# A change to a kernel

A Trainium2 kernel in raw Bass. Each change is traced through the code before it is run; then its result is given, and at the end why.

## The inputs

From the reference program:

~~~python
D_MODEL = 1024
BATCH = 1
SEQ = 1024
DEPTH = 2
DEC_BATCH = 8
DEC_SEQ = 16
PAST_LEN = 512
CHUNK = 64
HEAD_DIM = 64
D_MIX = D_MODEL
H_M = 4
GROUP_HEADS = (D_MIX // HEAD_DIM - H_M) // 3
H_A = GROUP_HEADS
H_B = GROUP_HEADS
H_C = GROUP_HEADS
W_A = H_A * HEAD_DIM
W_B = H_B * HEAD_DIM
W_C = H_C * HEAD_DIM
W_M = H_M * HEAD_DIM
ROT_DIM = HEAD_DIM // 4
ROPE_THETA = 500000.0
H_IDX = 4
D_IDX = HEAD_DIM
TOPK_MAX = 256
Q_BLOCK = 128
BAND_CHUNKS = 8
BAND = BAND_CHUNKS * CHUNK
REL_CLIP = 128
N_MEM = 256
EPS = 1e-6
F32 = jnp.float32
IN_SPLITS = (('a_q', W_A), ('a_k', HEAD_DIM), ('a_v', HEAD_DIM), ('a_qi', H_IDX * D_IDX), ('a_ki', D_IDX),
             ('a_wi', H_IDX), ('a_g', W_A),
             ('b_q', W_B), ('b_k', W_B), ('b_v', W_B), ('b_f', H_B), ('b_g', W_B),
             ('c_q', W_C), ('c_k', W_C), ('c_v', W_C), ('c_g', W_C),
             ('m_q', W_M), ('m_g', W_M))
D_IN = sum(size for _, size in IN_SPLITS)
def setup_inputs(seed: int = 0) -> dict:
    key = jax.random.key(seed)
    ks = jax.random.split(key, 24)
    nrm = lambda k, shape, s=1.0: s * jax.random.normal(k, shape, F32)
    c_keep = min(BAND, PAST_LEN)
    return {
        'x_prompt': nrm(ks[0], (BATCH, SEQ, D_MODEL)),
        'x_sample': nrm(ks[1], (DEC_BATCH, DEC_SEQ, D_MODEL)),
        'cache_a_k': nrm(ks[2], (DEPTH, DEC_BATCH, PAST_LEN, HEAD_DIM)),
        'cache_a_v': nrm(ks[3], (DEPTH, DEC_BATCH, PAST_LEN, HEAD_DIM)),
        'cache_a_kidx': nrm(ks[4], (DEPTH, DEC_BATCH, PAST_LEN, D_IDX)),
        'cache_b_k': nrm(ks[5], (DEPTH, DEC_BATCH, PAST_LEN, H_B, HEAD_DIM)),
        'cache_b_v': nrm(ks[6], (DEPTH, DEC_BATCH, PAST_LEN, H_B, HEAD_DIM)),
        'cache_b_logf': jax.nn.log_sigmoid(nrm(ks[7], (DEPTH, DEC_BATCH, PAST_LEN, H_B))),
        'cache_c_k': nrm(ks[8], (DEPTH, DEC_BATCH, c_keep, H_C, HEAD_DIM)),
        'cache_c_v': nrm(ks[9], (DEPTH, DEC_BATCH, c_keep, H_C, HEAD_DIM)),
        'cache_mem_k': nrm(ks[10], (DEPTH, DEC_BATCH, N_MEM, H_M, HEAD_DIM)),
        'cache_mem_v': nrm(ks[11], (DEPTH, DEC_BATCH, N_MEM, H_M, HEAD_DIM)),
        'mem_prompt': nrm(ks[12], (BATCH, N_MEM, D_MODEL)),
        'w_in': nrm(ks[13], (DEPTH, D_MODEL, D_IN), D_MODEL ** -0.5),
        'w_out': nrm(ks[14], (DEPTH, D_MIX, D_MODEL), D_MIX ** -0.5),
        'g_norm': 1.0 + nrm(ks[15], (DEPTH, D_MODEL), 0.01),
        'b_f': nrm(ks[16], (DEPTH, H_B), 0.1),
        'c_bias': nrm(ks[17], (DEPTH, H_C, 2 * REL_CLIP + 1), 0.1),
        'g_mem': 1.0 + nrm(ks[18], (DEPTH, D_MODEL), 0.01),
        'w_mem_kv': nrm(ks[19], (DEPTH, D_MODEL, 2 * W_M), D_MODEL ** -0.5),
        'g_final': 1.0 + nrm(ks[20], (D_MODEL,), 0.01),
    }
def setup_inputs(seed=0):
    import zlib
    import numpy as np
    out = dict(_drawn_inputs(seed))
    spreads = {}
    factors = {'cache_b_logf': 3.803, 'g_norm': 5.109, 'c_bias': 8.0, 'g_mem': 5.677, 'g_final': 5.894}
    for name, (base, spread) in spreads.items():
        noise = np.random.default_rng([zlib.crc32(name.encode()), seed]).standard_normal(out[name].shape)
        drawn = base * np.exp(spread * noise) if base else spread * noise
        out[name] = __import__('jax').numpy.asarray(drawn.astype(out[name].dtype))
    for name, factor in factors.items():
        out[name] = (out[name] * factor).astype(out[name].dtype)
    return out
~~~

## The kernel

This version passes the check below. Parts that the changes do not touch are left out, as marked.

~~~python
from contextlib import ExitStack
import numpy as np
import concourse.bass as bass
from concourse import mybir
F32 = mybir.dt.float32
ALU = mybir.AluOpType
ACT = mybir.ActivationFunctionType
P = 128
D = 1024
KT = D // P
SEQ = 1024
NT = SEQ // P
ST_ = NT
TILES = list(range(NT + 1))
TOK = SEQ + P
DEPTH = 2
NORMS = NT + 1 + 2
R, STEPS = 8, 16
PAIRS = R // 2
PAST = 512
H, HD = 4, 64
W = H * HD
MEM = 256
TOPK_P = min(256, SEQ // 4)
TOPK_S = min(256, (PAST + STEPS) // 4)
ROT = 8
EPS = 1e-6
NEG = -1.0e30
TAKEN = -3.0e38
SKEYS = PAST + P
CHUNKS = ["A1", "mm", "B1", "B2", "C1", "C2", "M1", "A2", "O0", "O1"]
BRANCHES = "BCMA"
UNITS = {"B": ["B1", "B2"], "C": ["C1", "C2"], "M": ["M1"], "A": ["A2"]}
RING = 5
AHEAD = 2
PHASES = ["B", "C", "MA"]
LAG = 2
SPARE_UNIT = {"B1": 7.0, "C1": 7.0, "A2": 5.6}
SPARE_OTHER = 5.8
SPARE_ITEM = [0.05, 1.0]
GCOL = {"A": 0, "B": W, "C": 2 * W, "M": 3 * W}
XL = 767
C_ID, C_TRI, C_CM, C_FULL, C_CAUS, C_SELT, C_SEL, C_PM, C_HM, C_ROPE = np.cumsum(
    [0, 128, 128, 256, 224, 224, 128, 32, 4, 4]).tolist()
NCONST = C_ROPE + 9 * 16
SEL_TILES = [t for t in range(NT) if (t + 1) * P > TOPK_P]
SC_OFF = {t: sum(u + 1 for u in SEL_TILES if u < t) * P for t in SEL_TILES + [ST_]}
FILL = -TOPK_S % 8
SC_W = SC_OFF[ST_] + SKEYS + FILL
def chunk_tiles(c):
    return [0, 1] if c == "mm" else TILES
def key_tiles(br, t):
    return {"A": range(t + 1), "B": range(t + 1), "C": range(max(0, t - 4), t + 1), "M": range(2)}[br]
def attention_items(br, t):
    j = t - (NT - PAIRS if br == "A" else 0)
    return [(br, h, t) for h in range(H)] + ([(br, j, f"s{j}")] if 0 <= j < PAIRS else [])
def is_sample(item):
    return isinstance(item[2], str)
def blocks(item):
    if is_sample(item):
        return 2 if item[0] == "M" else 5
    return len(key_tiles(item[0], item[2]))
def topk_rounds():
    out = []
    pairs = list(zip(SEL_TILES[0::2], SEL_TILES[1::2]))
    for pair in pairs[:2] + [(ST_,)] + pairs[2:]:
        n = (TOPK_S + FILL if pair == (ST_,) else TOPK_P) // 8
        out += [tuple((t, i, i == n - 1) for t in pair) for i in range(n)]
    return out
def layer_order():
# ... lines 71 to 77 left out
    def select(time):
        spare[0] += time
        while rounds and spare[0] > 0:
            x = rounds.pop(0)
            o.append(("K", x))
            spare[0] -= sum(cost(t) for t, _, _ in x)
# ... lines 84 to 86 left out
        at = lambda i: pushed[i] if i >= 0 else None
# ... lines 88 to 104 left out
    def turn_last():
        if unit[0]:
            c, t = unit[0]
            o.append(("TR", c, t))
            if t == ST_ and c in ("C1", "M1"):
                o.append(("Q", (c[0], 0, "s0")))
            unit[0] = None
    def project(c, t):
        if o[-1][0] != "P" and since[0] < len(pushed):
            turn_last()
        since[0] = len(pushed)
        select(SPARE_UNIT.get(c, SPARE_OTHER))
        o.append(("P", c, t))
        turn_last()
        unit[0] = (c, t)
# ... lines 120 to 137 left out
    queue = []
    def attend(keep):
        while len(queue) > keep:
            push(queue.pop(0))
    for phase in PHASES:
        chunks = [c for br in phase for c in UNITS[br]]
        for t in [ST_] + TILES[:NT]:
# ... lines 145 to 155 left out
                if t == ST_:
                    attend(len(queue) // 2 if n == 0 else 0)
                else:
                    attend(LAG if n else (len(queue) + LAG) // 2)
            new = [attention_items(br, t) for br in phase] if t < NT else []
            while any(new):
                queue += [x.pop(0) for x in new if x]
    turn_last()
    others = [("OT", t, g) for t in TILES for g in range(2)]
    while queue or pushed[-4:] != [None] * 4:
        push(queue.pop(0) if queue else None)
        if others[0][1] < NT - 1:
            o.append(others.pop(0))
# ... lines 169 to 175 left out
    def __init__(self, sem, events, worth=lambda e: 1, credit=0):
        self.sem, self.credit, self.upto = sem, credit, {}
        n = 0
        for e in events:
            assert e not in self.upto, e
            n += worth(e)
            self.upto[e] = n
        self.layer = n
        self.list = list(events)
    def at(self, event):
        return self.credit + self.upto[event]
    def before(self, n):
        return self.credit + (self.upto[self.list[n - 1]] if n else 0)
class Units:
    def __init__(self, sem, name, aps, uses):
        n = len(aps)
        self.aps, self.slot = aps, {u: i % n for i, u in enumerate(uses)}
        self.filled = [Signal(sem(f"{name}{k}_filled"), uses[k::n]) for k in range(n)]
        self.emptied = [Signal(sem(f"{name}{k}_emptied"), uses[k::n], credit=1) for k in range(n)]
        self.index = {u: i // n for i, u in enumerate(uses)}
    def ap(self, use):
        return self.aps[self.slot[use]]
    def fill(self, use):
        return self.filled[self.slot[use]]
    def empty(self, use):
        return self.emptied[self.slot[use]]
    def free(self, use):
        return self.empty(use).before(self.index[use])
def encoder(nc, d):
    order = layer_order()
    items = [s[1] for s in order if s[0] == "S"]
    with ExitStack() as ctx:
        def sb(name, *shape):
            return ctx.enter_context(nc.sbuf_tensor(name, [P] + list(shape), F32))
        def sem(name):
            return ctx.enter_context(nc.semaphore(name))
        hT = sb("hT", KT, TOK)
        wring = sb("wring", 2, KT * 512)
        qT = sb("qT", H, TOK)
        kA = sb("kA", 2, TOK)
        kv = sb("kv", H * TOK)
        kT = kv[:, 0:2 * TOK].rearrange("p (g c) -> p g c", g=2)
        vX = kv[:, 2 * TOK:].rearrange("p (t c) -> p t c", c=W)
        gain = kv[:, 0:D]
        qTA = kv[:, :].rearrange("p (h c) -> p h c", h=H)
        vA = sb("vA", 9, HD)
        gate = sb("gate", 9, W)
        bias = sb("bias", H * 5 * P + SKEYS)
        gateA = bias[:, 0:(NT + 1) * W].rearrange("p (t c) -> p t c", c=W)
        gains = bias[:, 0:2 * D].rearrange("p (n c) -> p n c", n=2)
        halves = bias[:, 0:2 * D].rearrange("p (h c) -> p h c", h=H)
# ... lines 227 to 236 left out
        con = sb("con", NCONST + 1)
        qs = sb("qs", 2, P)
        qsA = qs[:, 0, :]
# ... lines 240 to 252 left out
        psS = ctx.enter_context(nc.psum_tensor("psS", [P, 2, 1024], F32))
        psT = ctx.enter_context(nc.psum_tensor("psT", [P, 2, 512], F32))
        psX = ctx.enter_context(nc.psum_tensor("psX", [P, 2, 512], F32))
        ident = con[:, C_ID:C_ID + P]
# ... lines 257 to 279 left out
        S = Units(sem, "scores", [psS[:, k, :] for k in range(2)], s_uses)
        T = Units(sem, "turned", [psT[:, k, :] for k in range(2)], t_uses)
        X = Units(sem, "acc", [psX[:, k, :] for k in range(2)], x_uses)
# ... lines 283 to 301 left out
        v_stored = Signal(sem("v_stored"), [u for u in [("mm", 0), ("mm", 1)] + v_units], lambda e: 16)
# ... lines 303 to 307 left out
        wmask_ready = Signal(sem("wmask_ready"), ["w"])
# ... lines 309 to 317 left out
        qs_ready = Signal(sem("qs_ready"), qs_uses)
# ... lines 319 to 326 left out
        cdmas = lambda u: 2 if u[1] == "k" and (u[0][0] == "is" or u[0][1][0] == "A") else 1
        cache_loaded = [Signal(sem(f"cache{k}_loaded"), [u for u in cache_loads if cslot[u] == k],
                               lambda u: 16 * cdmas(u)) for k in range(RING)]
        early = lambda x: x[2] < NT // 2
        b_items = [x for x in items if x[0] == "B" and not is_sample(x) and not early(x)]
        last_early = [x for x in items if x[0] == "B" and not is_sample(x) and early(x)][-1]
        zeroed = Signal(sem("queries_zeroed"), ["A"])
        halves_loaded = Signal(sem("bias_halves_loaded"), ["B"], lambda e: 16)
        pbias = [Signal(sem(f"prompt_bias{k}_loaded"), b_items[k::2], lambda e: 16) for k in range(2)]
        strips_loaded = Signal(sem("strips_loaded"), ["C"], lambda e: 16)
        sbias_loads = [("B", j) for j in range(PAIRS)] + [("C", 0)]
        sbias = Signal(sem("sample_bias_loaded"), sbias_loads, lambda e: 32)
        tmask = Signal(sem("token_mask_loaded"), ["m"], lambda e: 16)
# ... lines 340 to 360 left out
        last_prompt = {br: (br, H - 1, NT - 1) for br in BRANCHES}
        last_sample = {br: (br, PAIRS - 1, f"s{PAIRS - 1}") for br in BRANCHES}
        before = {"B": None, "C": "B", "M": "C"}
        def wait(eng, signal, event):
            eng.wait_ge(signal.sem, signal.at(event))
        def rows(ap, l, per_layer, first, n):
            return ap[bass.ds(l * per_layer + first, n), :]
        scratch = gate[:, 0:4, :].rearrange("p a b -> p (a b)")
        def queries(br):
            return qTA if br == "A" else qT
        def gates(br):
            return gateA if br == "A" else gate
        def buf(n):
            return work[:, n % 2, :]
        def turned_buf(n):
            return work[:, 2 + n % 2, :]
        n_item = {x: n for n, x in enumerate(items)}
        def next_layer(eng, name):
            eng.drain().then_inc(layer_over, 1)
            eng.wait_ge(go[name], 1)
            eng.sem_clear(go[name])
        block = ctx.enter_context(nc.Block())
        @block.sync
        def _(sp):
# ... lines 385 to 388 left out
            def load_chunk(l, c):
                n = CHUNKS.index(c)
                if n >= 2:
                    last = [s for s in order if s[0] == "P" and s[1] == CHUNKS[n - 2]][-1]
                    wait(sp, X.fill(last), last)
                sp.dma_start(wring[:, n % 2, :], rows(d["w"], l, len(CHUNKS) * P, n * P, P)
                             ).then_inc(w_loaded[n % 2].sem, 16)
# ... lines 396 to 437 left out
                def cache_upto(l, n):
                    while nxt[0] < n:
                        load_cache(l, cache_loads[nxt[0]])
                        nxt[0] += 1
# ... lines 442 to 480 left out
        def _(pe):
            pe.wait_ge(s_const, 16)
            pe.wait_ge(s_zero, 1)
            def turn(out, src):
                return pe.transpose(out, src, ident)
            with pe.Fori(0, DEPTH) as l:
                for s in order:
                    k = s[0]
                    if k == "turn":
                        n = s[1]
                        wait(pe, normed, n)
                        pe.wait_ge(S.empty(s).sem, S.free(s))
                        if n >= 2:
                            wait(pe, h_act, n - 2)
# ... lines 495 to 497 left out
                    elif k == "P":
# ... lines 499 to 504 left out
                        if c == "O0":
                            wait(pe, merged, ("OA", t))
                        pe.wait_ge(X.empty(s).sem, X.free(s))
                        w = 456 if c == "A1" else 512
                        wv = wring[:, n % 2, :].rearrange("p (k c) -> p k c", k=KT)
# ... lines 510 to 516 left out
                    elif k == "TR" and s in T.slot:
                        c, t = s[1:]
                        wait(pe, worked if c in ("A1", "A2") else staged, (c, t))
                        pe.wait_ge(T.empty(s).sem, T.free(s))
                        src = stage[:, slot_of[(c, t)], :]
                        nb = {"A1": 3, "B1": 4, "C1": 4}.get(c, 2)
                        for b in range(nb):
                            mm = turn(T.ap(s)[:, b * P:(b + 1) * P], src[:, b * P:(b + 1) * P])
                        mm.then_inc(T.fill(s).sem, 1)
                    elif k == "ip":
                        _, t, h = s
                        wait(pe, turned, ("A1", 8))
                        pe.wait_ge(S.empty(s).sem, S.free(s))
                        L = (t + 1) * P
                        for c0 in range(0, L, 512):
                            mm = pe.matmul(S.ap(s)[:, c0:min(L, c0 + 512)], qT[:, h, t * P:(t + 1) * P],
                                           kA[:, 0, c0:min(L, c0 + 512)], start=True, stop=True)
                        mm.then_inc(S.fill(s).sem, 1)
                    elif k == "wrow":
                        wait(pe, wmask_ready, "w")
                        pe.wait_ge(X.empty(s).sem, X.free(s))
                        pe.matmul(X.ap(s)[:, 0:16], con[:, C_SELT:C_SELT + P], wmask[:, :], start=True, stop=True
                                  ).then_inc(X.fill(s).sem, 1)
                    elif k == "is":
                        j = s[1]
                        wait(pe, qs_ready, s)
                        wait(pe, cache_loaded[cslot[(s, "k", None)]], (s, "k", None))
                        pe.wait_ge(S.empty(s).sem, S.free(s))
                        kc = cache[:, cslot[(s, "k", None)], :]
                        for r in range(2):
# ... lines 547 to 550 left out
                    elif k == "iw":
                        j = s[1]
                        wait(pe, relued, ("is", j))
                        wait(pe, scored, ("wrow",))
                        pe.wait_ge(S.empty(s).sem, S.free(s))
                        r = buf(n_work[("is", j)])
                        o = S.ap(s)[32 * j:32 * j + 32, :]
                        pe.matmul(o[:, 0:PAST], wsel[:, j, :], r[:, 0:PAST], start=True, stop=True)
                        pe.matmul(o[:, PAST:SKEYS], wsel[:, j, :], r[:, PAST:SKEYS], start=True, stop=True
                                  ).then_inc(S.fill(s).sem, 1)
                    elif k == "S":
                        br, h, t = s[1]
                        o = S.ap(s)
                        wait(pe, turned, ({"A": "A2", "M": "M1"}.get(br, br + "1"), ST_ if is_sample(s[1]) else t))
                        pe.wait_ge(S.empty(s).sem, S.free(s))
                        if is_sample(s[1]):
                            wait(pe, qs_ready, s)
# ... lines 568 to 592 left out
                                        pe.matmul(o[:, n:SKEYS], qs[:, g, :], kT[:, g, SEQ:TOK], start=(g == 0), stop=False)
                                    base = C_CAUS if br == "B" else C_FULL
                                    mm = pe.matmul(o[:, n:SKEYS], ident, con[:, base + 96 - 32 * j:base + 96 - 32 * j + P],
                                                   start=False, stop=True)
                            mm.then_inc(S.fill(s).sem, 1)
                        else:
                            kb = key_tiles(br, t)
                            keys = {"A": kA[:, 1, :], "B": kT[:, h // 2, :], "C": kT[:, h // 2, :], "M": mK[:, h // 2, :]}[br]
                            k0, L = kb[0] * P, len(kb) * P
                            q = queries(br)[:, h, t * P:(t + 1) * P]
                            plain = L - P if br == "B" else L
                            for c0 in range(0, plain, 512):
                                c1 = min(plain, c0 + 512)
                                mm = pe.matmul(o[:, c0:c1], q, keys[:, k0 + c0:k0 + c1], start=True, stop=True)
                            if br == "B":
                                pe.matmul(o[:, plain:L], q, keys[:, k0 + plain:k0 + L], start=True, stop=False)
                                mm = pe.matmul(o[:, plain:L], ident, con[:, C_TRI:C_TRI + P], start=False, stop=True)
                            mm.then_inc(S.fill(s).sem, 1)
                    elif k == "T":
                        wait(pe, probs, s[1])
                        p = buf(n_item[s[1]])
                        nb = blocks(s[1])
                        for g in range((nb + 3) // 4):
                            u = (s, g)
                            pe.wait_ge(T.empty(u).sem, T.free(u))
                            for b in range(4 * g, min(nb, 4 * g + 4)):
                                mm = turn(T.ap(u)[:, (b - 4 * g) * P:(b - 4 * g + 1) * P], p[:, b * P:(b + 1) * P])
                            mm.then_inc(T.fill(u).sem, 1)
                    elif k == "V":
# ... lines 622 to 624 left out
                        wait(pe, pt_act, s[1])
                        pe.wait_ge(X.empty(s).sem, X.free(s))
                        if br in "BC":
                            wait(pe, staged, (br + "2", ST_ if is_sample(s[1]) else t))
                        o = X.ap(s)
                        if is_sample(s[1]):
# ... lines 631 to 652 left out
                    elif k == "R":
                        j = s[1][1]
                        wait(pe, om_ready, s[1])
                        pe.wait_ge(X.empty(s).sem, X.free(s))
                        pe.matmul(X.ap(s)[32 * j:32 * j + 32, 0:W], con[:, C_SEL:C_SEL + 32],
                                  turned_buf(n_item[s[1]])[:, 0:W], start=True, stop=True).then_inc(X.fill(s).sem, 1)
                    elif k == "OT":
                        g = s[2]
                        wait(pe, o_loaded[g], s)
                        pe.wait_ge(T.empty(s).sem, T.free(s))
                        for b in range(3):
                            mm = turn(T.ap(s)[:, b * P:(b + 1) * P], stage[:, g, b * P:(b + 1) * P])
                        mm.then_inc(T.fill(s).sem, 1)
                    elif k == "OA":
                        t = s[1]
                        wait(pe, gated, last_sample["A"] if t == ST_ else ("A", H - 1, t))
                        pe.wait_ge(T.empty(s).sem, T.free(s))
                        for b in range(2):
                            mm = turn(T.ap(s)[:, b * P:(b + 1) * P], gateA[:, t, b * P:(b + 1) * P])
# ... lines 672 to 674 left out
        def _(act):
            def root(t, sem_, count):
                nc.scalar.activation(scratch, xs[:, t, :], ACT.Square, accum_out=final[:, 0, t:t + 1]).then_inc(sem_, 1)
                act.wait_ge(sem_, count)
                return nc.scalar.activation(final[:, 1, t:t + 1], final[:, 0, t:t + 1], ACT.Sqrt,
                                            scale=1.0 / D, bias=con[:, NCONST:NCONST + 1])
# ... lines 681 to 685 left out
            with act.Fori(0, DEPTH) as l:
                for s in order:
                    k = s[0]
                    if k == "norm" and s[1] >= AHEAD:
# ... lines 690 to 692 left out
                        else:
                            wait(act, mem_loaded[n - NT - 1], n)
                        src = xs[:, n, :] if n <= ST_ else work[:, n % 4, :]
                        nc.scalar.activation(scratch, src, ACT.Square, accum_out=rstd[:, 0, n:n + 1]
# ... lines 697 to 716 left out
                    elif k == "P" and s[1][0] != "O":
# ... lines 718 to 740 left out
                        else:
# ... lines 742 to 744 left out
                            elif c == "A2":
                                wait(act, logits, last_prompt["C"])
                            elif t == ST_:
                                wait(act, X.fill(("P", "mm", 1)), ("P", "mm", 1))
                                act.wait_ge(v_stored.sem, v_stored.at(("mm", 1)))
                            if c == "C2" and t in (ST_, 0):
                                use = ("V", (last_sample if t == ST_ else last_prompt)["B"])
                                wait(act, X.fill(use), use)
                                wait(act, v_stored, ("B2", NT - 1))
                            if c in ("B2", "C2"):
                                nc.scalar.copy(vX[:, t, :], x[:, 0:W])
                            else:
                                nc.scalar.copy(sg[:, 0:W], x[:, 0:W])
                            nc.scalar.activation(sg[:, W:2 * W], x[:, W:2 * W], ACT.Tanh, scale=0.5)
                            nc.scalar.mul(gates(c[0])[:, t, :], x[:, W:2 * W], 0.5).then_inc(X.empty(s).sem, 1)
                        act.drain().then_inc(staged.sem, 1)
                    elif k == "TR" and s in T.slot:
                        c, t = s[1:]
                        wait(act, T.fill(s), s)
                        if c == "A2" and t == ST_:
                            wait(act, zeroed, "A")
                        if c in ("B1", "C1", "M1") and t in (ST_, 0):
                            prev = before[c[0]]
                            use = ("is", PAIRS - 1) if not prev else ("S", (last_sample if t == ST_ else last_prompt)[prev])
                            wait(act, S.fill(use), use)
                            if t == ST_:
                                wait(act, qs_ready, use)
                        tp = T.ap(s)
                        cols = slice(t * P, (t + 1) * P)
                        if c == "mm":
                            nc.scalar.copy(mK[:, :, cols], tp[:, 0:W].rearrange("p (g c) -> p g c", g=2)
                                           ).then_inc(T.empty(s).sem, 1)
                        else:
                            for hp in range(2):
                                half = slice(64 * hp, 64 * hp + 64)
                                last = nc.scalar.mul(queries("A" if c == "A2" else "B")[half, hp:H:2, cols],
                                                     tp[half, 0:W].rearrange("p (g c) -> p g c", g=2), HD ** -0.5)
                            if c in ("B1", "C1"):
                                last = nc.scalar.copy(kT[:, :, cols], tp[:, W:2 * W].rearrange("p (g c) -> p g c", g=2))
                            if c == "A1":
                                for src in range(2):
                                    for dst in range(2):
                                        last = nc.scalar.copy(kA[64 * dst:64 * dst + 64, src, cols],
                                                              tp[64 * src:64 * src + 64, W:W + P])
                            last.then_inc(T.empty(s).sem, 1)
                        act.drain().then_inc(turned.sem, 1)
                    elif k == "F":
# ... lines 792 to 795 left out
                    elif k in ("ip", "is"):
                        n = n_work[s]
                        L = (s[1] + 1) * P if k == "ip" else SKEYS
# ... lines 799 to 809 left out
                    elif k == "S":
                        x_ = s[1]
                        L = blocks(x_) * P
# ... lines 813 to 845 left out
                        act.drain().then_inc(merged.sem, 1)
                next_layer(act, "scalar")
            root(ST_, s_summed, AHEAD + 1).then_inc(s_last, 1)
        @block.vector
        def _(dve):
            v = nc.vector
            v.memset(qT[:, :, :], 0.0)
            v.memset(qs[:, :, :], 0.0)
            v.memset(credit[:, :], 0.0).then_inc(s_zero, 1)
            dve.wait_ge(s_zero, 1)
            dve.wait_ge(s_const, 16)
            def rotate(sg, heads, t):
                a = sg[:, 0:heads * HD].rearrange("p (h d) -> p h d", h=heads)
                x1, x2 = a[:, :, 0:ROT], a[:, :, ROT:2 * ROT]
# ... lines 860 to 871 left out
            with dve.Fori(0, DEPTH) as l:
# ... lines 873 to 875 left out
                for s in order:
                    k = s[0]
                    if k == "norm":
# ... lines 879 to 892 left out
                        v.scalar_tensor_tensor(out=work[:, n % 4, :], in0=src, scalar=rstd[:, 2, n:n + 1],
                                               in1=gain if n <= ST_ else gains[:, 1, :], op0=ALU.mult, op1=ALU.mult).then_inc(normed.sem, 1)
                    elif k == "turn":
                        n = s[1]
# ... lines 897 to 900 left out
                        else:
                            dst = gate[:, :, :].rearrange("p a b -> p (a b)")[:, 4 * MEM:8 * MEM].rearrange(
                                "p (k c) -> p k c", k=4)[:, :, (n - 9) * P:(n - 8) * P]
                        v.tensor_copy(dst, src).then_inc(S.empty(s).sem, 1)
                        dve.drain().then_inc(h_dve.sem, 1)
                    elif k == "P" and (s[1], s[2]) in worked.upto:
# ... lines 907 to 940 left out
                    elif k == "ip":
                        _, t, h = s
                        L = (t + 1) * P
# ... lines 944 to 991 left out
                    elif k == "K":
                        rows_ = []
                        for t, i, end in s[1]:
                            L = SKEYS + FILL if t == ST_ else (t + 1) * P
# ... lines 996 to 1006 left out
                    elif k == "S":
# ... lines 1008 to 1010 left out
                        L = blocks(x_) * P
# ... lines 1012 to 1065 left out
                    elif k == "V":
# ... lines 1067 to 1074 left out
                        if is_sample(x_):
# ... lines 1076 to 1078 left out
                            v.scalar_tensor_tensor(out=turned_buf(n)[:, 0:W].rearrange("p (h d) -> p h d", h=H), in0=o, scalar=ri,
                                                   in1=con[:, C_HM:C_HM + 4].unsqueeze(2).to_broadcast([P, H, HD]),
                                                   op0=ALU.mult, op1=ALU.mult).then_inc(X.empty(s).sem, 1)
                            dve.drain().then_inc(om_ready.sem, 1)
                        else:
# ... lines 1084 to 1087 left out
                    elif k == "R":
# ... lines 1089 to 1091 left out
                        ga = gates(s[1][0])[r0, ST_, :]
                        v.tensor_tensor(ga, X.ap(s)[r0, 0:W], ga, ALU.mult).then_inc(X.empty(s).sem, 1)
                        dve.drain().then_inc(gated.sem, 1)
                next_layer(dve, "vector")
            v.reciprocal(final[:, 0, 0:NT], final[:, 1, 0:NT])
            dve.drain()
            for t in TILES:
# ... lines 1099 to 1102 left out
                v.scalar_tensor_tensor(out=xs[:, t, :], in0=xs[:, t, :], scalar=final[:, 0, t:t + 1],
                                       in1=gain, op0=ALU.mult, op1=ALU.mult).then_inc(fin_done, 1)
        @block.gpsimd
        def _(pool):
# ... lines 1107 to 1110 left out
            pool.wait_ge(s_const, 16)
            def store(dst, src, sem_, **kw):
                pool.dma_start(dst, src, **kw).then_inc(sem_, 16)
            with pool.Fori(0, DEPTH) as l:
                def out_rows(name, t):
                    if t == ST_:
                        return rows(d["s" + name], l, P, 0, P)
                    return rows(d["p" + name], l, SEQ, t * P, P)
# ... lines 1119 to 1130 left out
                            pool.dma_start(d["xr"][h * P:(h + 1) * P, :], d["xl"][h:h + 1, :].to_broadcast([P, XL])
                                           ).then_inc(lines_sem, 16)
                def prompt_bias(m):
                    _, h, t = b_items[m]
                    L = (t + 1) * P
                    pool.dma_start(gains[:, m % 2, 0:L], d["fp"][h:h + 1, 0:L].to_broadcast([P, L])).then_inc(pbias[m % 2].sem, 16)
                def sample_bias(br, j):
                    for r in range(2):
                        if br == "B":
                            src = bass.AP(d["fs"].tensor, (2 * j + r) * SKEYS, [[R * SKEYS, H], [0, STEPS], [1, SKEYS]])
                        else:
                            src = bass.AP(d["xr"].tensor, P - 1, [[P * XL, H], [XL - 1, STEPS], [1, PAST + STEPS]])
                        pool.dma_start(sbias_[64 * r:64 * r + 64, 0:src.shape[-1]], src).then_inc(sbias.sem, 16)
                for s in order:
                    k = s[0]
                    if k == "P" and s[1][0] != "O":
                        c, t = s[1:]
                        sg = stage[:, slot_of[(c, t)], :]
                        done = stored[slot_of[(c, t)]].sem
                        if (c, t) == ("A2", ST_):
                            use = ("V", last_prompt["C"])
                            wait(pool, X.fill(use), use)
                            wait(pool, v_stored, ("C2", NT - 1))
                            pool.drain()
                            g.memset(qTA[64:128, 0:H:2, :], 0.0)
                            pool.drain()
                            g.memset(qTA[0:64, 1:H:2, :], 0.0)
                            pool.drain().then_inc(zeroed.sem, 1)
                        if (c, t) == ("B2", ST_):
                            wait(pool, normed, NORMS - 1)
                            wait(pool, f_dma, "out")
                            src = bass.AP(d["fp"].tensor, 0, [[0, P], [SEQ, H], [1, SEQ // 2]])
                            pool.dma_start(halves, src).then_inc(halves_loaded.sem, 16)
                            sample_bias("B", 0)
# ... lines 1165 to 1168 left out
                        elif c == "A1":
# ... lines 1170 to 1175 left out
                            if t == ST_:
                                for j in range(PAIRS):
                                    last = g.tensor_scalar(wmask[:, 4 * j:4 * j + 4], wi[:, ST_, :], con[:, C_PM + j:C_PM + j + 1],
                                                           None, ALU.mult)
                                last.then_inc(wmask_ready.sem, 1)
                        elif c in ("B1", "C1"):
                            if c == "B1" or t >= 4:
# ... lines 1183 to 1218 left out
                    elif k == "Q" and s[1] in range(PAIRS):
                        j = s[1]
                        if j == 0:
                            wait(pool, turned, ("A1", 8))
                        else:
                            wait(pool, S.fill(("is", j - 1)), ("is", j - 1))
                        last = g.tensor_copy(qsA[:, :].rearrange("p (r h i) -> p r h i", r=2, h=H),
                                             qT[:, :, SEQ + 32 * j:SEQ + 32 * j + 32].rearrange("p h (r i) -> p r h i", r=2))
                        last.then_inc(qs_ready.sem, 1)
                    elif k == "Q":
                        x_ = s[1]
                        br, j, t = x_
                        if j == 0:
                            wait(pool, turned, ({"A": "A2", "M": "M1"}.get(br, br + "1"), ST_))
                        prs = [y for y in items[:n_item[x_]] if is_sample(y)]
                        if prs:
                            wait(pool, S.fill(("S", prs[-1])), ("S", prs[-1]))
                        src = queries(br)[:, :, SEQ + 32 * j:SEQ + 32 * j + 32].rearrange("p h (r i) -> p r h i", r=2)
                        if br == "A":
                            if j == 0:
                                wait(pool, S.fill(("is", PAIRS - 1)), ("is", PAIRS - 1))
                            g.tensor_scalar(selj[:, :], con[:, C_SELT:C_SELT + P], con[:, C_PM + j:C_PM + j + 1], None,
                                            ALU.mult).then_inc(selj_ready.sem, 1)
                            last = g.tensor_copy(qsA[:, :].rearrange("p (r h i) -> p r h i", r=2, h=H), src)
                        else:
                            if br == "B" and j == 0:
                                wait(pool, S.fill(("is", PAIRS - 1)), ("is", PAIRS - 1))
                                g.memset(qs[:, :, :], 0.0)
                                pool.drain()
                            for gg in range(2):
                                dst = qs[:, gg, :].rearrange("p (r h i) -> p r h i", r=2, h=H)[:, :, 2 * gg:2 * gg + 2, :]
                                last = g.tensor_copy(dst, src[:, :, 2 * gg:2 * gg + 2, :])
                        last.then_inc(qs_ready.sem, 1)
                    elif k == "S":
                        x_ = s[1]
                        br, h, t = x_
                        if br == "B" and (is_sample(x_) or x_ == last_early or not early(x_)):
                            wait(pool, logits, x_)
# ... lines 1257 to 1281 left out
def constants():
    con = np.zeros((P, NCONST + 1), np.float32)
# ... lines 1284 to 1292 left out
            w[p[ok], 96 + STEPS * r[ok] + step] = 0
        con[:, base:base + 224] = w
    con[:, C_SELT:C_SELT + P] = (p[:, None] % 32 == (STEPS * r + i)[None, :])
    con[:, C_SEL:C_SEL + 32] = ((STEPS * r + i)[:, None] == np.arange(32)[None, :])
    con[:, C_PM:C_PM + 4] = (p[:, None] // 32 == np.arange(4)[None, :])
    con[:, C_HM:C_HM + 4] = (h[:, None] == np.arange(4)[None, :])
    inv = np.float32(500000.0) ** (-np.arange(ROT, dtype=np.float32) / np.float32(ROT))
    for t in TILES:
        pos = (t * P + p if t < NT else PAST + p % STEPS).astype(np.float32)
        ang = (pos[:, None] * inv[None, :].astype(np.float32)).astype(np.float32)
        con[:, C_ROPE + 16 * t:C_ROPE + 16 * t + 8] = np.cos(ang.astype(np.float64))
        con[:, C_ROPE + 16 * t + 8:C_ROPE + 16 * t + 16] = np.sin(ang.astype(np.float64))
    con[:, NCONST] = EPS
# ... lines 1306 to 1311 left out
    off, cols = 0, {}
# ... lines 1313 to 1315 left out
        cols[name] = w_in[:, :, off:off + n]
# ... lines 1317 to 1330 left out
    con, tmask = constants()
# ... lines 1332 to 1344 left out
_OUTS = {"y": (TOK, D), "pa_k": (DEPTH * SEQ, HD), "pa_v": (DEPTH * SEQ, HD), "pa_ki": (DEPTH * SEQ, HD),
# ... lines 1346 to 1350 left out
_SCRATCH = {"xres": (TOK, D), "oscr": (TOK, 3 * W), "lfnat": (TOK, H), "fp": (H, SEQ), "fs": (H * R, SKEYS), "xl": (H, XL),
            "xr": (H * P, XL)}
def kernel(**inputs):
# ... lines 1354 to 1357 left out
    d = {n: nc.dram_tensor(f"in_{n}", a.shape, F32, kind="ExternalInput").ap() for n, a in arrays.items()}
    d |= {n: nc.dram_tensor(f"out_{n}", s, F32, kind="ExternalOutput").ap() for n, s in _OUTS.items()}
    d |= {n: nc.dram_tensor(f"scratch_{n}", s, F32, kind="Internal").ap() for n, s in _SCRATCH.items()}
# ... lines 1361 to 1370 left out
~~~

## The check

Each version is built for the chip and then run in the instruction-level simulator with its race detector on. The run must end, and the outputs must be finite and agree with the reference within bounds. A version can fail by a data race, a semaphore race, a deadlock, NaN or inf, wrong values, a read of memory that it has not written, or a refusal by the build. The simulator fills memory that was never written with NaN and refuses most reads of bytes that still belong to an earlier tile.

## Change 1, to the kernel above

~~~diff
--- before.py
+++ after.py
@@ -40,8 +40,8 @@
 SPARE_ITEM = [0.05, 1.0]
 GCOL = {"A": 0, "B": W, "C": 2 * W, "M": 3 * W}
 XL = 767
-C_ID, C_TRI, C_CM, C_FULL, C_CAUS, C_SELT, C_SEL, C_PM, C_HM, C_ROPE = np.cumsum(
-    [0, 128, 128, 256, 224, 224, 128, 32, 4, 4]).tolist()
+C_ID, C_TRI, C_CM, C_FULL, C_CAUS, C_SELT, C_SEL, C_PM, C_HM, C_HALF, C_ROPE = np.cumsum(
+    [0, 128, 128, 256, 224, 224, 128, 32, 4, 4, 2]).tolist()
 NCONST = C_ROPE + 9 * 16
 SEL_TILES = [t for t in range(NT) if (t + 1) * P > TOPK_P]
 SC_OFF = {t: sum(u + 1 for u in SEL_TILES if u < t) * P for t in SEL_TILES + [ST_]}
@@ -159,7 +159,9 @@
                     attend(LAG if n else (len(queue) + LAG) // 2)
             new = [attention_items(br, t) for br in phase] if t < NT else []
             while any(new):
-                queue += [x.pop(0) for x in new if x]
+                for x in new:
+                    queue += x[:2]
+                    del x[:2]
     turn_last()
     others = [("OT", t, g) for t in TILES for g in range(2)]
     while queue or pushed[-4:] != [None] * 4:
@@ -211,13 +213,13 @@
             return ctx.enter_context(nc.semaphore(name))
         hT = sb("hT", KT, TOK)
         wring = sb("wring", 2, KT * 512)
-        qT = sb("qT", H, TOK)
+        qT = sb("qT", 2, TOK)
         kA = sb("kA", 2, TOK)
         kv = sb("kv", H * TOK)
         kT = kv[:, 0:2 * TOK].rearrange("p (g c) -> p g c", g=2)
         vX = kv[:, 2 * TOK:].rearrange("p (t c) -> p t c", c=W)
         gain = kv[:, 0:D]
-        qTA = kv[:, :].rearrange("p (h c) -> p h c", h=H)
+        qTA = kv[:, 0:2 * TOK].rearrange("p (g c) -> p g c", g=2)
         vA = sb("vA", 9, HD)
         gate = sb("gate", 9, W)
         bias = sb("bias", H * 5 * P + SKEYS)
@@ -330,7 +332,6 @@
         early = lambda x: x[2] < NT // 2
         b_items = [x for x in items if x[0] == "B" and not is_sample(x) and not early(x)]
         last_early = [x for x in items if x[0] == "B" and not is_sample(x) and early(x)][-1]
-        zeroed = Signal(sem("queries_zeroed"), ["A"])
         halves_loaded = Signal(sem("bias_halves_loaded"), ["B"], lambda e: 16)
         pbias = [Signal(sem(f"prompt_bias{k}_loaded"), b_items[k::2], lambda e: 16) for k in range(2)]
         strips_loaded = Signal(sem("strips_loaded"), ["C"], lambda e: 16)
@@ -523,15 +524,21 @@
                         for b in range(nb):
                             mm = turn(T.ap(s)[:, b * P:(b + 1) * P], src[:, b * P:(b + 1) * P])
                         mm.then_inc(T.fill(s).sem, 1)
-                    elif k == "ip":
+                    elif k == "ip" and s[2] % 2 == 0:
                         _, t, h = s
+                        both = [s, (k, t, h + 1)]
                         wait(pe, turned, ("A1", 8))
-                        pe.wait_ge(S.empty(s).sem, S.free(s))
+                        for u in both:
+                            pe.wait_ge(S.empty(u).sem, S.free(u))
                         L = (t + 1) * P
                         for c0 in range(0, L, 512):
-                            mm = pe.matmul(S.ap(s)[:, c0:min(L, c0 + 512)], qT[:, h, t * P:(t + 1) * P],
-                                           kA[:, 0, c0:min(L, c0 + 512)], start=True, stop=True)
-                        mm.then_inc(S.fill(s).sem, 1)
+                            c1 = min(L, c0 + 512)
+                            for hp, u in enumerate(both):
+                                half = slice(64 * hp, 64 * hp + 64)
+                                mm = pe.matmul(S.ap(u)[:, c0:c1], qT[half, h // 2, t * P:(t + 1) * P],
+                                               kA[half, 0, c0:c1], start=True, stop=True)
+                                if c1 == L:
+                                    mm.then_inc(S.fill(u).sem, 1)
                     elif k == "wrow":
                         wait(pe, wmask_ready, "w")
                         pe.wait_ge(X.empty(s).sem, X.free(s))
@@ -558,7 +565,7 @@
                         pe.matmul(o[:, 0:PAST], wsel[:, j, :], r[:, 0:PAST], start=True, stop=True)
                         pe.matmul(o[:, PAST:SKEYS], wsel[:, j, :], r[:, PAST:SKEYS], start=True, stop=True
                                   ).then_inc(S.fill(s).sem, 1)
-                    elif k == "S":
+                    elif k == "S" and (is_sample(s[1]) or s[1][1] % 2 == 0):
                         br, h, t = s[1]
                         o = S.ap(s)
                         wait(pe, turned, ({"A": "A2", "M": "M1"}.get(br, br + "1"), ST_ if is_sample(s[1]) else t))
@@ -596,18 +603,29 @@
                                                    start=False, stop=True)
                             mm.then_inc(S.fill(s).sem, 1)
                         else:
+                            both = [s, (k, (br, h + 1, t))]
+                            pe.wait_ge(S.empty(both[1]).sem, S.free(both[1]))
                             kb = key_tiles(br, t)
                             keys = {"A": kA[:, 1, :], "B": kT[:, h // 2, :], "C": kT[:, h // 2, :], "M": mK[:, h // 2, :]}[br]
                             k0, L = kb[0] * P, len(kb) * P
-                            q = queries(br)[:, h, t * P:(t + 1) * P]
+                            q = queries(br)[:, h // 2, t * P:(t + 1) * P]
                             plain = L - P if br == "B" else L
                             for c0 in range(0, plain, 512):
                                 c1 = min(plain, c0 + 512)
-                                mm = pe.matmul(o[:, c0:c1], q, keys[:, k0 + c0:k0 + c1], start=True, stop=True)
+                                for hp, u in enumerate(both):
+                                    half = slice(64 * hp, 64 * hp + 64)
+                                    mm = pe.matmul(S.ap(u)[:, c0:c1], q[half, :], keys[half, k0 + c0:k0 + c1],
+                                                   start=True, stop=True)
+                                    if br != "B" and c1 == L:
+                                        mm.then_inc(S.fill(u).sem, 1)
                             if br == "B":
-                                pe.matmul(o[:, plain:L], q, keys[:, k0 + plain:k0 + L], start=True, stop=False)
-                                mm = pe.matmul(o[:, plain:L], ident, con[:, C_TRI:C_TRI + P], start=False, stop=True)
-                            mm.then_inc(S.fill(s).sem, 1)
+                                for hp, u in enumerate(both):
+                                    half = slice(64 * hp, 64 * hp + 64)
+                                    pe.matmul(S.ap(u)[:, plain:L], q[half, :], keys[half, k0 + plain:k0 + L],
+                                              start=True, stop=False)
+                                for u in both:
+                                    pe.matmul(S.ap(u)[:, plain:L], ident, con[:, C_TRI:C_TRI + P], start=False, stop=True
+                                              ).then_inc(S.fill(u).sem, 1)
                     elif k == "T":
                         wait(pe, probs, s[1])
                         p = buf(n_item[s[1]])
@@ -761,8 +779,6 @@
                     elif k == "TR" and s in T.slot:
                         c, t = s[1:]
                         wait(act, T.fill(s), s)
-                        if c == "A2" and t == ST_:
-                            wait(act, zeroed, "A")
                         if c in ("B1", "C1", "M1") and t in (ST_, 0):
                             prev = before[c[0]]
                             use = ("is", PAIRS - 1) if not prev else ("S", (last_sample if t == ST_ else last_prompt)[prev])
@@ -775,10 +791,8 @@
                             nc.scalar.copy(mK[:, :, cols], tp[:, 0:W].rearrange("p (g c) -> p g c", g=2)
                                            ).then_inc(T.empty(s).sem, 1)
                         else:
-                            for hp in range(2):
-                                half = slice(64 * hp, 64 * hp + 64)
-                                last = nc.scalar.mul(queries("A" if c == "A2" else "B")[half, hp:H:2, cols],
-                                                     tp[half, 0:W].rearrange("p (g c) -> p g c", g=2), HD ** -0.5)
+                            last = nc.scalar.mul(queries("A" if c == "A2" else "B")[:, :, cols],
+                                                 tp[:, 0:W].rearrange("p (g c) -> p g c", g=2), HD ** -0.5)
                             if c in ("B1", "C1"):
                                 last = nc.scalar.copy(kT[:, :, cols], tp[:, W:2 * W].rearrange("p (g c) -> p g c", g=2))
                             if c == "A1":
@@ -849,7 +863,6 @@
         @block.vector
         def _(dve):
             v = nc.vector
-            v.memset(qT[:, :, :], 0.0)
             v.memset(qs[:, :, :], 0.0)
             v.memset(credit[:, :], 0.0).then_inc(s_zero, 1)
             dve.wait_ge(s_zero, 1)
@@ -1134,6 +1147,11 @@
                     _, h, t = b_items[m]
                     L = (t + 1) * P
                     pool.dma_start(gains[:, m % 2, 0:L], d["fp"][h:h + 1, 0:L].to_broadcast([P, L])).then_inc(pbias[m % 2].sem, 16)
+                def own_halves(q, j, hp, heads, gg=0):
+                    dst = qs[:, gg, :].rearrange("p (r h i) -> p h r i", r=2, h=H)[:, heads.start + hp:heads.stop:2]
+                    src = q[:, heads.start // 2:heads.stop // 2, SEQ + 32 * j:SEQ + 32 * j + 32]
+                    return g.tensor_scalar(dst, src.rearrange("p g (r i) -> p g r i", r=2),
+                                           con[:, C_HALF + hp:C_HALF + hp + 1], None, ALU.mult)
                 def sample_bias(br, j):
                     for r in range(2):
                         if br == "B":
@@ -1147,15 +1165,6 @@
                         c, t = s[1:]
                         sg = stage[:, slot_of[(c, t)], :]
                         done = stored[slot_of[(c, t)]].sem
-                        if (c, t) == ("A2", ST_):
-                            use = ("V", last_prompt["C"])
-                            wait(pool, X.fill(use), use)
-                            wait(pool, v_stored, ("C2", NT - 1))
-                            pool.drain()
-                            g.memset(qTA[64:128, 0:H:2, :], 0.0)
-                            pool.drain()
-                            g.memset(qTA[0:64, 1:H:2, :], 0.0)
-                            pool.drain().then_inc(zeroed.sem, 1)
                         if (c, t) == ("B2", ST_):
                             wait(pool, normed, NORMS - 1)
                             wait(pool, f_dma, "out")
@@ -1222,8 +1231,8 @@
                             wait(pool, turned, ("A1", 8))
                         else:
                             wait(pool, S.fill(("is", j - 1)), ("is", j - 1))
-                        last = g.tensor_copy(qsA[:, :].rearrange("p (r h i) -> p r h i", r=2, h=H),
-                                             qT[:, :, SEQ + 32 * j:SEQ + 32 * j + 32].rearrange("p h (r i) -> p r h i", r=2))
+                        for hp in range(2):
+                            last = own_halves(qT, j, hp, slice(0, H))
                         last.then_inc(qs_ready.sem, 1)
                     elif k == "Q":
                         x_ = s[1]
@@ -1233,21 +1242,21 @@
                         prs = [y for y in items[:n_item[x_]] if is_sample(y)]
                         if prs:
                             wait(pool, S.fill(("S", prs[-1])), ("S", prs[-1]))
-                        src = queries(br)[:, :, SEQ + 32 * j:SEQ + 32 * j + 32].rearrange("p h (r i) -> p r h i", r=2)
                         if br == "A":
                             if j == 0:
                                 wait(pool, S.fill(("is", PAIRS - 1)), ("is", PAIRS - 1))
                             g.tensor_scalar(selj[:, :], con[:, C_SELT:C_SELT + P], con[:, C_PM + j:C_PM + j + 1], None,
                                             ALU.mult).then_inc(selj_ready.sem, 1)
-                            last = g.tensor_copy(qsA[:, :].rearrange("p (r h i) -> p r h i", r=2, h=H), src)
+                            for hp in range(2):
+                                last = own_halves(qTA, j, hp, slice(0, H))
                         else:
                             if br == "B" and j == 0:
                                 wait(pool, S.fill(("is", PAIRS - 1)), ("is", PAIRS - 1))
                                 g.memset(qs[:, :, :], 0.0)
                                 pool.drain()
                             for gg in range(2):
-                                dst = qs[:, gg, :].rearrange("p (r h i) -> p r h i", r=2, h=H)[:, :, 2 * gg:2 * gg + 2, :]
-                                last = g.tensor_copy(dst, src[:, :, 2 * gg:2 * gg + 2, :])
+                                for hp in range(2):
+                                    last = own_halves(qT, j, hp, slice(2 * gg, 2 * gg + 2), gg)
                         last.then_inc(qs_ready.sem, 1)
                     elif k == "S":
                         x_ = s[1]
@@ -1296,6 +1305,7 @@
     con[:, C_SEL:C_SEL + 32] = ((STEPS * r + i)[:, None] == np.arange(32)[None, :])
     con[:, C_PM:C_PM + 4] = (p[:, None] // 32 == np.arange(4)[None, :])
     con[:, C_HM:C_HM + 4] = (h[:, None] == np.arange(4)[None, :])
+    con[:, C_HALF:C_HALF + 2] = (p[:, None] // 64 == np.arange(2)[None, :])
     inv = np.float32(500000.0) ** (-np.arange(ROT, dtype=np.float32) / np.float32(ROT))
     for t in TILES:
         pos = (t * P + p if t < NT else PAST + p % STEPS).astype(np.float32)
~~~

### Trace

1. The hunks in order.
 - Constants: C_HALF (2 columns) goes in before C_ROPE.
 - `layer_order`: the queue takes two items per branch per turn.
 - qT shrinks to 2 groups, and qTA becomes `kv[:, 0:2 * TOK]`.
 - The `zeroed` signal is dropped.
 - PE "ip" and prompt "S": one even-head step does both heads, on partitions 0-63 and 64-127, into two S slots; odd-head steps do nothing.
 - ACT: the TR wait on `zeroed` goes, and the query copy becomes one full-width `mul`.
 - DVE: the qT memset goes.
 - Pool: `own_halves` is added, the qTA memsets with their waits go, and three Q paths use the helper.
 - `constants` fills C_HALF.

2. Constant offsets. The cumsum gives 0, 128, 256, 512, 736, 960, 1088, 1120, 1124, 1128, 1130 for eleven names. C_HM keeps 4 columns (1124-1127), C_HALF has 1128-1129 and C_ROPE starts at 1130. `con` is sized from NCONST and EPS is written at NCONST. The columns agree. SBUF use falls by 2*1152*4 = 9216 bytes per partition from qT and grows by 8 for con.

3. Head layout. Old: head hp+2g lay in half hp at index hp+2g, zeros elsewhere. New: `tp[:, 0:W]` viewed (g c) puts head 2g+hp in half hp of group g. PE reads `qT[half, h // 2, ...]` with h even, so u0 is head h in half 0 and u1 is head h+1 in half 64. Keys: kT and mK groups h//2 hold the same two heads by half. kA is written for all four (src, dst), so both halves of kA[:, 0] and kA[:, 1] hold the key. The old 128-row product added zeros from the other half, so the K=64 product is the same sum.

4. Does qT lose a needed zero fill? A1 TR writes all 128 partitions and both groups for every tile in TILES, and ip waits for `turned` of ("A1", 8). Nothing printed reads an unwritten column.

5. PE operands. Both operands start at partition 0 or 64, K=64, N at most 512, fp32 out. The row tile follows from the start partition. The form is legal.

6. Could two row tiles write one bank, which the Trainium skill's PSUM page calls a collision? S slots are `psS[:, k, :]`, 1024 fp32 = two banks each. For ip with t=7, L=1024: u0 bank 0, u1 its own bank 0, then u0 bank 1, u1 bank 1. u0 is always rows 0-63 and u1 always rows 64-127. If the two uses are consecutive in `s_uses`, their slots are i%2 and (i+1)%2, never the same. When a later pair swaps the slots, the empty wait separates them.

7. B tail. t=0: plain=0, the loop is empty, tail [0:128]. t=4: L=640, plain=512. t=7: plain=896, chunks 0-512 and 512-896, tail 896-1024. The tail start=True clears written bits for its bank; the completed chunk keeps its data. u1's tail start is in another bank, so u0's bits survive until the `ident` matmul with start=False. That matmul spans all rows and the same quadrants, so it overlaps the row groups of both tails; matmuls also start and complete in program order. Fill is attached to each ident matmul. Sound.

8. Fill counts otherwise. C: t=7, L=640, the chunk ending at 640 increments both. M: L=256, one chunk. ip with t=2: L=384, one chunk. Each use gets exactly one increment, and no later read for that use follows.

9. Are head pairs adjacent? attention_items gives h0..h3, then perhaps a sample. Taking two each: phase B gives h0 h1, h2 h3, sample. MA at t=4 gives M0 M1 A0 A1 M2 M3 A2 A3, then A's s0. No sample splits a pair. `attend` may stop between h and h+1, which admits P and TR steps; these use X and T. ip adjacency and `s_uses` are left out, so a use of S between ip pairs cannot be excluded there.

10. Can the early wait for both slots deadlock? At even item n, PE needs n-1 emptied. DVE empties it in step S(n-1), earlier in the shared order. Writing buf((n-1)%2) needs T(n-3). The order pushes with a four-deep tail covering S, T, V, R, which suggests T lags by one. At lag one or two, T(n-3) already precedes S(n) on PE. The exact lags are left out. PE depends on no step after S(n).

11. Do A items move ahead of their top-k rounds? Old order M0 A0 M1 A1 M2 A2 M3 A3; new positions of A0..A3 are 2, 3, 6, 7 against 1, 3, 5, 7. None is earlier. Phases B and C have one branch, so b_items order and pbias slots are unchanged.

12. Removed block's waits: X.fill of the last C V, and v_stored ("C2", 7). They protected vX, which qTA formerly covered. The new qTA ends at 2*TOK, where vX begins, so only kT is overwritten. Who guards kT? At P of A2, ACT has `wait(act, logits, last_prompt["C"])`. That logits event follows PE's fill for (C, 3, 7), and C samples (t=0..3) come before it. TR A2 is later on ACT. Closed for the ST_ columns too. At a layer's end, completion of v_stored before reuse or clearing rests on left-out lines; the removed wait would matter only if nothing else there collects that semaphore.

13. Overwriting qT between branches: TR of B1/C1/M1 at t=0 waits S.fill of last_prompt, h=3, the odd head, whose increment comes last. At ST_ it waits the last sample's S.fill and qs_ready. No pair read is outstanding.

14. `own_halves`. For slice(0,4), hp=1: dst heads 1 and 3, strides 32, 64, 1, counts 2, 2, 16; src groups 0 and 1. Shapes match. For gg=1, hp=0: head 2, src group 1; hp=1: head 3. The C_HALF scalar zeroes the other half, reproducing the old zeros; src is finite everywhere. Pool touches only SBUF.

15. Do the two unfenced Pool writes race? They write disjoint heads and each Q7 core handles its own partitions in order, so the last completion covers the first. Before them comes the S.fill wait for the previous reader, or a drain after the B memset.

16. Stale qs groups: B, C and M need qs[:, 0] heads 2-3 zero. The B memset provides it after the "is" use. M samples come at t=0..3 and A samples at t=4..7, so A's full write of group 0 never precedes an M sample.

17. Weighing. No fault follows from the printed lines. The riskiest new access is the paired writes into both score slots with the early second empty wait; `slot = i % n` and the two-at-a-time queue close it for S, while ip order is unseen. The kT overwrite is closed by the logits wait. The forecast is a pass, with residual risk in ip ordering and the layer-end collection of v_stored.

Verdict before the run: it passes the check (chance of passing: 80 in 100).

### Result

The version passed the check. It also gave the right result on a Trainium2 chip.

## Why change 1 passed

A near version failed with a data race:

~~~text
RaceCondition: Serialization hazard (Pool instruction with Q7 core 4 reading SBUF partitions 64-79 then Pool instruction with Q7 core 0 reading SBUF partitions 64-79): the earlier instruction is Pool instruction #50 and engine Pool is only synchronized with Pool instructions through #22 when the current instruction issues; two Q7 cores both reading, or both writing, the same 16 SBUF partitions at the same time can corrupt data and hang the Pool engine (seen on trn2 hardware). Make the Pool engine wait for the earlier instruction's completion before it issues the current one.
Earlier instruction:
[cut]
~~~

From that version to this one:

~~~diff
--- before.py
+++ after.py
@@ -41,6 +41,6 @@
 GCOL = {"A": 0, "B": W, "C": 2 * W, "M": 3 * W}
 XL = 767
-C_ID, C_TRI, C_CM, C_FULL, C_CAUS, C_SELT, C_SEL, C_PM, C_HM, C_ROPE = np.cumsum(
-    [0, 128, 128, 256, 224, 224, 128, 32, 4, 4]).tolist()
+C_ID, C_TRI, C_CM, C_FULL, C_CAUS, C_SELT, C_SEL, C_PM, C_HM, C_HALF, C_ROPE = np.cumsum(
+    [0, 128, 128, 256, 224, 224, 128, 32, 4, 4, 2]).tolist()
 NCONST = C_ROPE + 9 * 16
 SEL_TILES = [t for t in range(NT) if (t + 1) * P > TOPK_P]
@@ -160,5 +160,7 @@
             new = [attention_items(br, t) for br in phase] if t < NT else []
             while any(new):
-                queue += [x.pop(0) for x in new if x]
+                for x in new:
+                    queue += x[:2]
+                    del x[:2]
     turn_last()
     others = [("OT", t, g) for t in TILES for g in range(2)]
@@ -1147,8 +1149,8 @@
                     pool.dma_start(gains[:, m % 2, 0:L], d["fp"][h:h + 1, 0:L].to_broadcast([P, L])).then_inc(pbias[m % 2].sem, 16)
                 def own_halves(q, j, hp, heads, gg=0):
-                    half = slice(64 * hp, 64 * hp + 64)
-                    dst = qs[half, gg, :].rearrange("p (r h i) -> p h r i", r=2, h=H)[:, heads.start + hp:heads.stop:2]
-                    src = q[half, heads.start // 2:heads.stop // 2, SEQ + 32 * j:SEQ + 32 * j + 32]
-                    return g.tensor_copy(dst, src.rearrange("p g (r i) -> p g r i", r=2))
+                    dst = qs[:, gg, :].rearrange("p (r h i) -> p h r i", r=2, h=H)[:, heads.start + hp:heads.stop:2]
+                    src = q[:, heads.start // 2:heads.stop // 2, SEQ + 32 * j:SEQ + 32 * j + 32]
+                    return g.tensor_scalar(dst, src.rearrange("p g (r i) -> p g r i", r=2),
+                                           con[:, C_HALF + hp:C_HALF + hp + 1], None, ALU.mult)
                 def sample_bias(br, j):
                     for r in range(2):
@@ -1304,4 +1306,5 @@
     con[:, C_PM:C_PM + 4] = (p[:, None] // 32 == np.arange(4)[None, :])
     con[:, C_HM:C_HM + 4] = (h[:, None] == np.arange(4)[None, :])
+    con[:, C_HALF:C_HALF + 2] = (p[:, None] // 64 == np.arange(2)[None, :])
     inv = np.float32(500000.0) ** (-np.arange(ROT, dtype=np.float32) / np.float32(ROT))
     for t in TILES:
~~~

The easiest place to break is `own_halves`, the Pool helper that fills `qs`. Each head must land in one 64-partition half, with zeros in the other.

The near version sliced `half = slice(64 * hp, 64 * hp + 64)`, so with `hp` 1 the `tensor_copy` started at partition 64 and its Q7 core 0 read partitions 64-79. An earlier instruction starting at partition 0 reads those same partitions with core 4. Nothing made Pool wait between them: the message says Pool was synchronized only through #22 while the earlier instruction was #50. The earlier instruction's text is cut, so which instruction it is stays unknown. The later one must start at partition 64, and the only Pool start partition that differs between the two versions is that of the `hp` 1 copy; the other differing lines add the `C_HALF` constant and change the queue order.

This version takes `qs[:, gg, :]` and `q[:, ...]` over all 128 partitions and zeroes the other half with `con[:, C_HALF + hp:C_HALF + hp + 1]`. Every core keeps its own 16 partitions, so neighbouring Pool instructions need no wait against this hazard. The rule that two cores must not both read, or both write, the same 16 partitions at once comes from the message. The removed `g.memset(qTA[64:128, 0:H:2, :], 0.0)` also started at 64, but `pool.drain()` stood on both sides of it.

On the PE, the paired row tiles write different `psS` slots, so they share no bank, as the skill page requires.

The trace in hindsight. The forecast was right, but its main risk was elsewhere. Step 15 reached the deciding fact, "each Q7 core handles its own partitions in order", without asking what a start at partition 64 would do. It is also false in "Before them comes the S.fill wait for the previous reader, or a drain": the first indexer copy, `j == 0`, waits only on `turned` for `("A1", 8)`.

Step 10's "At even item n" is false: the condition is an even head, and after four heads and a sample `("B", 0, 1)` is item 5. Its T lag was a guess.

Step 13 is false for B1: `before["B"]` is None, so its TR at t=0 and at ST_ waits for the S.fill of `("is", PAIRS - 1)`, not of a last prompt or sample item. Whether that wait also covers the ip pairs' reads of qT depends on the ip order, which is not printed.

Steps 9 and 12 left ip order and the layer-end collection of `v_stored` to unprinted lines; the pass settles both in the simulator. Step 6's bank separation for S holds.

To carry over. When a Pool instruction is changed to work on part of the partitions, check its start partition: a start of 64 moves the Q7 cores, so an unfenced neighbour starting at 0 can put two cores on the same 16 partitions. A full-height operand with a per-partition 0/1 scalar avoids the shift.
